# Hybrid SSD and LRU block followed by a product-key expert layer

A Trainium2 kernel in Tile, and a series of changes to it. Each change is traced through the code, then its result is given.

The kernel streams weight tiles from HBM through the `raw` and `hl` rings of four slots each, multiplies them on TensorE into PSUM banks, and finishes the results on ScalarE, VectorE and GpSimd. After the mixer it finds the top experts per token, packs them into per-column lists with one-hot matmuls (`prep`, `l_step`, `l_dec`), and gathers expert rows by indirect DMA. The `u_quad` loop of 25 × 8 slots carries the dense products, and each slot also runs `mid()` for deferred work, `bg_pay` for the background list `bg`, a gate step (in even slots from 22, in every slot from 160) and `tick()`. Tile inserts every semaphore from the order in which the code issues its instructions, and hands out slots per tag.

## The inputs

The reference program's inputs, by name, type and shape:

~~~text
x: float32 [1, 256, 2048]
c: float32 [1, 2048]
w_ada: float32 [1, 2048, 12288]
b_ada: float32 [1, 12288]
norm1_g: float32 [1, 2048]
w_in: float32 [1, 2048, 9248]
lru_conv_w: float32 [1, 4, 2048]
lru_conv_b: float32 [1, 2048]
lru_w_a: float32 [1, 16, 128, 128]
lru_b_a: float32 [1, 16, 128]
lru_w_i: float32 [1, 16, 128, 128]
lru_b_i: float32 [1, 16, 128]
lru_lambda: float32 [1, 2048]
ssd_conv_w: float32 [1, 4, 3072]
ssd_conv_b: float32 [1, 3072]
ssd_dt_bias: float32 [1, 32]
ssd_a_log: float32 [1, 32]
ssd_d: float32 [1, 32]
ssd_norm_g: float32 [1, 2048]
w_out: float32 [1, 4096, 2048]
norm2_g: float32 [1, 2048]
peer_w_q: float32 [1, 2048, 2048]
peer_sub_keys: float32 [1, 8, 2, 128, 128]
peer_u: float32 [1, 16384, 2048]
peer_v: float32 [1, 16384, 2048]
final_norm_g: float32 [2048]
~~~

## The kernel

This version passes the check below. Parts that the changes do not touch are left out, as marked.

~~~python
import math
from contextlib import ExitStack
import concourse.bass as bass
import concourse.tile as tile
from concourse import mybir
from concourse._compat import with_exitstack
FT = mybir.dt.float32
FR = mybir.dt.float32r
F16 = mybir.dt.float16
F8 = mybir.dt.float8e4
U32 = mybir.dt.uint32
I32 = mybir.dt.int32
AF = mybir.ActivationFunctionType
OP = mybir.AluOpType
AX = mybir.AxisListType
T = 256
D = 2048
KD = D // 128
EPS = 1e-6
NE = 73
JD = 28
J1 = 128 - JD
E1 = J1 * 128
GSCALE = 4096.0
JA = 48
GA, GB = 14, 15
GL = GA + GB
NQD = 2 * GL
NF = 4
NRAW = 4
NHL = 4
GD = 3
ADA_SSD, ADA_LRU, ADA_OUT = 0.65, 1.1, 0.74
N0 = 12
NQ = 4
NG = 8
ETILES = [72]
# ... lines 38 to 45 left out
KORDER = list(range(16, 32)) + list(range(16))
COLS = {}
# ... lines 48 to 53 left out
NCOL = _off
@with_exitstack
def hybrid_kernel(ctx, tc, xT, cols, w_ada, w_in, lru_w, w_o1, w_o2, w_q, keys, u_t, v_t, fng, out):
# ... lines 57 to 59 left out
    const = ctx.enter_context(tc.tile_pool(name="const", bufs=1))
    psum = ctx.enter_context(tc.tile_pool(name="psum", bufs=1, space=bass.MemoryType.PSUM))
    wp = ctx.enter_context(tc.tile_pool(name="wp", bufs=1))
    keep = ctx.enter_context(tc.tile_pool(name="keep", bufs=1))
    mixs = ExitStack()
    mix = mixs.enter_context(tc.tile_pool(name="mix", bufs=1))
    def bank(n):
        return psum.tile([128, 512], FT, name=f"b{n}")
    pair = keep.tile([128, 8, 256], FT, name="X01")
    def xbuf(i):
        return pair[:, 4 * i:4 * i + 4] if i < 2 else keep.tile([128, 4, 256], FT, name=f"X{i}")
    def bc(ap, *shape):
        return ap.to_broadcast(list(shape))
    cc = const.tile([128, NCOL], FT, name="cc")
    sp.dma_start(cc, cols)
    def col(name, i=0, n=1):
        o, w = COLS[name]
        return cc[:, o + i:o + i + n]
    ident = const.tile([128, 128], FT, name="ident")
    mask = mix.tile([128, 128], FT, name="mask")
    ones = const.tile([128, 128], FT, name="ones")
    epsc = const.tile([128, 48], FT, name="epsc")[:, 0:1]
# ... lines 82 to 111 left out
    def issue_dma():
        n = st["dma"]
        if n < len(items):
            raws[n] = wp.tile([128, 1024], FT, name="raw", bufs=NRAW)
# ... lines 116 to 120 left out
    def issue_split():
        n = st["split"]
        if n < len(items):
            r = raws.pop(n)
            t = wp.tile([128, 2, 1024], FR, name="hl", bufs=NHL)
# ... lines 126 to 130 left out
    def issue_lo(keep):
        while len(los) > keep:
            t, r = los.pop(0)
            dve.tensor_sub(t[:, 1], r, t[:, 0].bitcast(FT))
            issue_dma()
    def take():
        n = st["use"]
        st["use"] += 1
        return hls.pop(n)
    bg, bg2, stages, credit = [], [], [[] for _ in range(12)], [0.0]
    def defer(f, d=0):
        stages[d].append(f)
    def mid():
        fs = stages.pop(0)
        stages.append([])
        for f in fs:
            f()
# ... lines 148 to 155 left out
    def bg_pay(c):
        credit[0] = min(credit[0] + c, 6.0)
        n = 0
        while bg and bg[0][2] <= credit[0]:
            if bg[0][0] and n and not (n == 1 and len(bg[0]) > 3):
                break
            n += 1
            credit[0] -= bg[0][2]
            bg_pop()
    def bg_flush():
        while bg or bg2 or any(stages):
            bg_pop()
            mid()
# ... lines 169 to 182 left out
    cact = const.tile([128, 16], FT, name="cact")
    act.activation(cact, col("c", 0, 16), AF.Silu)
    lsp = mix.tile([128, 16], FT, name="lsp")
    lspn = mix.tile([128, 16], FT, name="lspn")
    tq = mix.tile([128, 5, 16], FT, name="tq")
# ... lines 188 to 192 left out
    nega = mix.tile([128, 16], FT, name="nega")[:, 0:1]
    act.activation(nega, col("alog"), AF.Exp)
    dve.tensor_scalar(nega, nega, -1.0, None, op0=OP.mult)
    mod = const.tile([128, 6, 16], FT, name="mod")
    ar, aw = {}, {}
    n_a = 64
    cz = mix.tile([128, 16, 32], FT, name="cz", tag="acsr")
    pool.memset(cz, 0.0)
    dve.tensor_copy(cz[:, :, 0], cact)
    arow = keep.tile([128, 2, 512], FT, name="X2")
    def ada_load(n):
        if n < n_a:
# ... lines 205 to 207 left out
            ar[n] = mix.tile([128, 2, 512], FT, name="adw", tag=tag, bufs=3 if tag == "aa" else 1)
# ... lines 209 to 226 left out
        def cols_pe():
            p = bank(6 + sec)
            for i in range(4):
                pe.matmul(p[:, i:i + 1], a[:, i * 128:(i + 1) * 128], ones[:, 0:1], start=True, stop=True)
            defer(lambda: ada_fin(q, sec, p))
# ... lines 232 to 247 left out
    xx = mix.tile([128, 2, 16, 256], FT, name="xx", tag="Y1")
# ... lines 249 to 257 left out
    rstd1 = mix.tile([128, 256], FT, name="rstd1", tag="rs")
# ... lines 259 to 263 left out
    hT = keep.tile([128, 16, 2, 256], FR, name="H")
    b0 = {}
    def w_pass(q, n, done=None, late=False):
        w = take()
        for i in range(2):
# ... lines 269 to 309 left out
    def ada_dma():
        n = ada["dma"]
        if n < len(adq):
            s, h, k = adq[n]
            adr[n] = mix.tile([128, 1024], FT, name="adr", bufs=2)
# ... lines 315 to 317 left out
    pedue = []
    def pe_due(slot):
        while pedue and pedue[0][0] <= slot:
            pedue.pop(0)[1]()
    def ada_step(slot):
# ... lines 323 to 327 left out
        if k == 0:
            ada["acc"] = mix.tile([128, 1024], FT, name="adacc", bufs=2)
# ... lines 330 to 335 left out
        if k == 15:
            a = ada["acc"]
            def fin():
                p = bank(ada["bank"])
                for i in range(8):
                    pe.matmul(p[:, i:i + 1], a[:, i * 128:(i + 1) * 128], ones[:, 0:1], start=True, stop=True)
                def add():
                    m = mod[:, s, 8 * h:8 * h + 8]
                    dve.tensor_add(m, p[:, :8], col("b_ada", 16 * s + 8 * h, 8))
                    if s == 3:
                        dve.scalar_tensor_tensor(m, m, 1.0, col("g2", 8 * h, 8), op0=OP.add, op1=OP.mult)
                defer(add)
            pedue.append((slot + 2, fin))
    adt = [0.0]
    def ada_tick(rate, slot):
        adt[0] += rate
        if adt[0] >= 1.0:
            adt[0] -= 1.0
            ada_step(slot)
    y_ssd = None
    y_lru = {}
    L = [f"L{i}" for i in range(8)]
    def conv(o, ps, w, bcol, after=None):
        act.activation(o, ps, AF.Identity, scale=w[3], bias=bcol)
        def taps():
            for d in (1, 2, 3):
                dve.scalar_tensor_tensor(o[:, d:], ps[:, :T - d], w[3 - d], o[:, d:], op0=OP.mult, op1=OP.add)
            if after:
                defer(after)
# ... lines 365 to 369 left out
        def pool_fin():
            pool.tensor_tensor(t, t, x, op=OP.mult)
            pool.tensor_tensor(o, t, x, op=OP.add)
        defer(pool_fin if on_pool else lambda: dve.scalar_tensor_tensor(o, t, 1.0, x, op0=OP.add, op1=OP.mult))
    def split_to(hi, lo, src):
        act.activation(hi, src, AF.Copy)
        dve.tensor_sub(lo, src, hi.bitcast(FT))
    def wide(ps, w, kk, x, k, first=0):
        c = slice(kk * 128, (kk + 1) * 128)
        pe.matmul(ps, w[:, 0, c], x[:, k].rearrange("p a b -> p (a b)"), start=(k == first), stop=False,
                  skip_group_check=True)
        pe.matmul(ps[:, :256], w[:, 1, c], x[:, k, 0], start=False, stop=(k == 15), skip_group_check=True)
    def halves(o, ps):
        act.activation(o, ps[:, 256:], AF.Copy)
        dve.tensor_tensor(o, ps[:, :256], o, op=OP.add)
    def halves_apart(o, ps, then=None):
        act.activation(o, ps[:, 256:], AF.Copy)
        def add():
            dve.tensor_tensor(o, ps[:, :256], o, op=OP.add)
            if then:
                defer(then)
        defer(add)
    S = {}
    acd = ctx.enter_context(tc.tile_pool(name="acd", bufs=1, space=bass.MemoryType.DRAM)).tile(
        [32, T], FT, name="acd")
    hcw = mix.tile([128, 96], FT, name="hcw")
    hcb = mix.tile([128, 24], FT, name="hcb")
    hsng = mix.tile([128, 136], FT, name="hsng")[:, 0:16]
    for o, n, w in ((hcw, "scw", 96), (hcb, "scb", 24), (hsng, "sng", 16)):
        dve.tensor_scalar(o, col(n, 0, w), 0.5, None, op0=OP.mult)
    def dt_evac(ps):
        t1 = mix.tile([128, 4, 256], FT, name="dtt1", tag=L[0])
        t2 = mix.tile([128, 4, 256], FT, name="dtt2", tag=L[1])
# ... lines 403 to 405 left out
        def part(a, b):
            def go():
                for f in ops[a:b]:
                    f()
            return go
# ... lines 411 to 418 left out
        def scan2():
            act.activation(t2[:, 2, :128], acs[:, :128], AF.Exp, scale=-1.0, bias=acs[:, 127:128])
            defer(lambda: dve.tensor_mul(t2[:, 2, :128], t2[:, 2, :128], o[:, :128]))
# ... lines 422 to 426 left out
        def cols_ew():
            S["cols"] = mix.tile([128, 8, 32], FT, name="scols")[:, 0:5]
            act.activation(S["cols"], S["pc"], AF.Copy)
# ... lines 430 to 433 left out
    def r_load(n):
        if n < 16:
            S["R"] = mix.tile([128, 512], FT, name="rb", tag="acsr")
            act.dma_start(S["R"], bass.AP(tensor=acd.tensor, offset=acd.offset + n * 512, ap=[[0, 128], [1, 512]]))
    def ssd_steps(g):
        h0 = 8 * g
        xs, zs, B, C = S["xs"], S["zs"], S["BC"][:, 0], S["BC"][:, 1]
        M, CE, Y, Z = {}, {}, {}, {}
# ... lines 442 to 446 left out
        def a_ew():
            cl = S["cols"]
            Z["xdt"] = mix.tile([128, 2, 512], FT, name="xdt", tag=L[2])
            Z["xs"] = mix.tile([128, 2, 512], FT, name="xdest", tag=L[4])
# ... lines 451 to 461 left out
        def b_ew():
            Z["t"] = t = mix.tile([128, 3, 128], FT, name="cbt", tag=L[5])
# ... lines 464 to 466 left out
        def st_pe():
            Z["st"] = bank(6)
            pe.matmul(Z["st"], Z["t"][:, 2], Z["xs"][:, 0], start=True, stop=True)
        def st_ew():
            act.activation(Z["xs"][:, 1], Z["st"], AF.Copy)
        def r_ew(m):
            cl = S["cols"]
            rv = S["R"].rearrange("p (h c l) -> p h c l", h=2, c=2)
            if m % 2 == 0:
                Z["D"] = mix.tile([128, 2, 512], FT, name="Dm", tag="aa", bufs=3)
# ... lines 477 to 486 left out
        def m_ew(m):
            dve.tensor_tensor(M[m], M[m], bc(Z["t"][:, None, 0:2], 128, 2, 2, 128), op=OP.mult)
            pool.tensor_tensor(CE[m], CE[m], bc(C[:, None, 128:], 128, 2, 128), op=OP.mult)
# ... lines 490 to 497 left out
        def y_ew(m):
            if m == 0:
                Z["y"] = mix.tile([128, 4, 256], FT, name="yv", tag=L[0])
                Z["sq"] = mix.tile([128, 4, 256], FT, name="sqv", tag=L[1])
# ... lines 502 to 504 left out
            def sq():
                act.activation(Z["sq"][:, m], y, AF.Square)
                if m:
                    defer(lambda: pool.tensor_tensor(Z["sq"][:, 0], Z["sq"][:, 0], Z["sq"][:, m], op=OP.add))
            defer(sq)
        def h_pe():
            Z["h"] = bank(6)
            pe.matmul(Z["h"][:, :256], ones, Z["sq"][:, 0], start=True, stop=True)
        def h_ew():
            Z["rs"] = rs = mix.tile([128, 256], FT, name="rstd", tag="rs")
# ... lines 515 to 520 left out
            def hi():
                for m in range(2):
                    act.activation(o[m][:, :, 0], sq[:, 2 * m:2 * m + 2], AF.Copy)
            def lo():
                for m in range(2):
                    dve.tensor_sub(o[m][:, :, 1], sq[:, 2 * m:2 * m + 2], o[m][:, :, 0].bitcast(FT))
# ... lines 527 to 547 left out
    LR = {"w": {}, "gg": {}}
    def lru_gates(b, i):
        h = 4 * b + i
        xc = LR["xc"][:, i]
        Z = {}
# ... lines 553 to 558 left out
        def g_ew():
            if i == 0:
                LR.update(a=xbuf(0),
                          m=xbuf(1),
                          gx=keep.tile([128, 4, 256], FT, name="X2"))
# ... lines 564 to 569 left out
    def lru_scan(b):
        def s1():
            LR["h"] = hh = keep.tile([128, 4, 256], FT, name="X3")
# ... lines 573 to 576 left out
            def s2():
                dve.scalar_tensor_tensor(m, hh, 1.0, m, op0=OP.add, op1=OP.mult)
            def s3():
                act.activation(m, m, AF.Sqrt)
                pool.tensor_tensor(gx, gx, m, op=OP.mult)
            defer(s2)
            defer(s3, 1)
        def s4():
            for i in range(4):
                dve.tensor_tensor_scan(LR["h"][:, i], LR["a"][:, i], LR["gx"][:, i], 0.0,
                                       op0=OP.mult, op1=OP.add)
        return [(None, s1, 0), (None, lambda: defer(s4, 1), 0)]
    def lru_out(b):
        t = LR["gg"][b]
        def o1():
            act.activation(t, t, AF.Gelu_apprx_tanh)
            pool.tensor_tensor(t, t, LR["h"], op=OP.mult)
        def o2():
            for q in range(2):
                n = 2 * b + q
                y_lru[n] = mix.tile([128, 2, 2, 256], FR, name="ylru", tag=L[n])
                act.activation(y_lru[n][:, :, 0], t[:, 2 * q:2 * q + 2], AF.Copy)
            def lo():
                for q in range(2):
                    y = y_lru[2 * b + q]
                    dve.tensor_sub(y[:, :, 1], t[:, 2 * q:2 * q + 2], y[:, :, 0].bitcast(FT))
# ... lines 603 to 605 left out
    def lru_w_load():
        nonlocal nw
        if nw < 16:
            t = mix.tile([128, 2, 128], FT, name="wai", bufs=2)
# ... lines 610 to 612 left out
    def evac(e, ps):
        nonlocal y_ssd
        if e == 72:
            y_ssd = mix.tile([128, 16, 2, 256], FR, name="yssd", tag="Y1")
            S["BCs"] = mix.tile([128, 2, 2, 256], FT, name="BCs", tag=L[6])
            S["tmp"] = mix.tile([128, 4, 256], FT, name="stmp", tag=L[7])
            S["nt"] = 0
            dt_evac(ps)
        elif e >= 48:
            after = None
            if e >= 64:
                g = e % 4
                if e < 68:
                    S["BC"] = S["BCs"][:, g % 2]
                    for n, t in enumerate(("xs", "zs")):
                        S[t] = (mix.tile([128, 4, 256], FT, name=t) if g == 3 else
# ... lines 629 to 645 left out
        elif e >= 16:
            b, i = divmod(e - 16, 4)
            if i == 0:
                LR["xc"] = mix.tile([128, 4, 256], FT, name="xct", tag="aa", bufs=3)
# ... lines 650 to 653 left out
        else:
            b, i = divmod(e, 4)
            if i == 0:
                LR["gg"][b] = mix.tile([128, 4, 256], FT, name="ggt", tag=(L[3], L[7], L[6], "aa")[b],
# ... lines 658 to 703 left out
    def x_load(i):
        x2[i] = xbuf(i)
        sp.dma_start(x2[i], xT[:, 4 * i:4 * i + 4, :])
    ssq = mix.tile([128, 256], FT, name="ssq", tag="acsr")
    x2d = ctx.enter_context(tc.tile_pool(name="x2d", bufs=1, space=bass.MemoryType.DRAM)).tile(
        [T, D], FT, name="x2d")
    def x2_evac(k, o, sq):
        xk = x2[k // 4][:, k % 4]
        dve.scalar_tensor_tensor(xk, o, mod[:, 2, k:k + 1], xk, op0=OP.mult, op1=OP.add)
        act.activation(sq, xk, AF.Square)
    def x2_rows(tb, q):
        P = {}
# ... lines 716 to 720 left out
        def r_ew():
            t = mix.tile([128, 512], FT, name="xrow", tag="aa", bufs=3)
            act.activation(t, P[0], AF.Copy)
            sp.dma_start(x2d[tb * 128:(tb + 1) * 128, q * 512:(q + 1) * 512], t)
        return r_pe, r_ew, 0
    h2 = keep.tile([128, 16, 2, 256], FR, name="H")
    sh = mix.tile([128, 4, 2], FR, name="sh", tag="tq")
# ... lines 728 to 735 left out
    def shift():
        act.activation(sh[:, :, 0], mod[:, 4, 0:4], AF.Copy)
        dve.tensor_sub(sh[:, :, 1], mod[:, 4, 0:4], sh[:, :, 0].bitcast(FT))
    def sqo(d):
        return mix.tile([128, 256], FT, name="sqo", tag=("xs", "zs")[d % 2])
# ... lines 741 to 835 left out
    rstd2 = mix.tile([128, 256], FT, name="rstd2", tag="rs")
# ... lines 837 to 852 left out
    def h2_t(n):
        if n < 16:
            k = horder[n]
            if k % 4 == 0:
                ht[k // 4] = mix.tile([128, 4, 256], FT, name="adr", bufs=2)
# ... lines 858 to 866 left out
    def q_pass(q):
        w = [take() for _ in range(NQ // 2)]
        for k in range(4 * q, 4 * q + 4):
            q_part(pq, w, k, range(NQ), 4, 15)
    def split2():
        for _ in range(NQ // 2):
            issue_split()
        issue_lo(0)
    h2_t(0)
    h2_t(1)
    for n, k in enumerate(horder):
        t = ht[k // 4][:, k % 4]
        if n % 2 and n > 4:
            act.activation(t, t, AF.Identity, scale=mod[:, 3, k:k + 1], bias=mod[:, 4, k:k + 1])
            act.activation(h2[:, k, 0], t, AF.Copy)
            h2_t(n + 2)
            dve.tensor_sub(h2[:, k, 1], t, h2[:, k, 0].bitcast(FT))
        else:
            act.activation(h2[:, k, 0], t, AF.Identity, bias=mod[:, 4, k:k + 1])
            if n > 4:
                h2_t(n + 2)
            dve.scalar_tensor_tensor(h2[:, k, 1], t, mod[:, 4, k:k + 1], h2[:, k, 0].bitcast(FT),
                                     op0=OP.add, op1=OP.subtract)
            if n <= 4:
# ... lines 891 to 900 left out
    pr = ctx.enter_context(tc.tile_pool(name="pr", bufs=1))
    tk = pr.tile([128, 8192], FT, name="tk")
    s1 = ctx.enter_context(tc.tile_pool(name="s1", bufs=1))
# ... lines 904 to 914 left out
    qT = pr.tile([128, 16, 256], FT, name="qT", tag="W0")
    kT = pr.tile([128, 16, 128], FT, name="kT", tag="W1")
    sp.dma_start(kT, keys)
    split2()
    split2()
    sub = [tk[:, i * 2048:(i + 1) * 2048].rearrange("p (a b) -> p a b", a=16) for i in range(2)]
    big = [tk[:, 4096 + i * 2048:4096 + (i + 1) * 2048] for i in range(2)]
    TK = []
    for tb in range(2):
        a = s1.tile([128, 2128 if tb == 0 else 1800], FT, name=f"ts{tb}")
        TK.append(dict(v16=a[:, 0:256].rearrange("p (e k) -> p e k", e=16),
                       xf=a[:, 256:512].rearrange("p (e k) -> p e k", e=16),
                       tv=a[:, 512:640].rearrange("p (h k) -> p h k", h=8),
                       kf=a[:, 640:896].rearrange("p (s h k) -> p s h k", s=2, h=8),
                       ij=a[:, 896:1152].rearrange("p (s h k) -> p s h k", s=2, h=8),
                       sm=a[:, 1152:1160],
# ... lines 931 to 933 left out
    ohr = s1.tile([128, 2048], FT, name="ohr")
    adga = ohr[:, 0:512]
    ohbs = [ohr[:, 512 + 8 * JD * i:512 + 8 * JD * (i + 1)].bitcast(F16).rearrange("p (t s j) -> p t s j", t=NG, s=2)
            for i in range(3)]
    iota = ohr[:, 1664:1680]
    iT = ohr[:, 1680:1808].bitcast(F16)
    jT = ohr[:, 1808:1936].bitcast(F16)
    tcon = ohr[:, 1936:1968].bitcast(F16).rearrange("p (f a b) -> p f a b", f=2, a=2)
    pool.iota(iota, pattern=[[1, 16]], base=0, channel_multiplier=0, allow_small_or_imprecise_dtypes=True)
    for i in range(2):
        pool.iota(tcon[:, 0, i], pattern=[[128, 16]], base=0, channel_multiplier=0,
                  allow_small_or_imprecise_dtypes=True)
        pool.memset(tcon[:, 1, i], 256.0 + 128.0 * i)
    tab = keep.tile([128, 1024], FT, name="X3")
    eV, gT = tab[:, 0:256].bitcast(U32), tab[:, 256:512]
    LV = tab[:, 512:512 + 8 * GL].bitcast(U32).rearrange("p (b g m) -> p b g m", b=2, g=4)
    LW = tab[:, 512 + 8 * GL:512 + 16 * GL].bitcast(U32).rearrange("p (b g m) -> p b g m", b=2, g=4)
    vx = pr.tile([128, D], FT, name="vx")
    S0 = pr.tile([128, D], FT, name="S0")
    lsm = pr.tile([128, 96], FT, name="lsm")
    iotac, wA, flag, cg = lsm[:, 0:32], lsm[:, 32:64], lsm[:, 64:72], lsm[:, 72:80].rearrange("p (s g) -> p s g", s=2)
    pool.iota(iotac, pattern=[[1, 32]], base=32, channel_multiplier=0, allow_small_or_imprecise_dtypes=True)
    EA, EB = JA * 128, (J1 - JA) * 128
    for i, x in enumerate((EA, EB)):
        for g in range(4):
            pool.memset(cg[:, i, g:g + 1], float(32 * g * x))
    LS = {}
    def list_tile():
        x = s1.tile([128, 2128], FT, name="lists", tag="ts0")
        LS["fld"] = x[:, 0:512].bitcast(F16).rearrange("p (f t) -> p f t", f=NF)
        LS["q16"], LS["m16"] = x[:, 512:640].bitcast(F16), x[:, 640:768].bitcast(F16)
        LS["iota16"], LS["iotam"] = x[:, 768:832].bitcast(F16), x[:, 832:848].bitcast(F16)
        o = 848
        for i in range(2):
            LS["E", i] = x[:, o:o + 4 * GL].bitcast(F16).rearrange("p (t m) -> p t m", t=NG)
            o += 4 * GL
            LS["mv", i] = x[:, o:o + 4 * NF * GL].bitcast(F16).rearrange("p (t f m) -> p t f m", t=NG, f=NF)
            o += 4 * NF * GL
        assert o <= 2016
        LS["eg"] = x[:, 848:848 + 8 * JD].bitcast(F16).rearrange("p (n t j) -> p n t j", n=2, t=NG)
        pool.iota(LS["iota16"], pattern=[[1, 128]], base=0, channel_multiplier=0,
                  allow_small_or_imprecise_dtypes=True)
        pool.iota(LS["iotam"], pattern=[[1, 32]], base=0, channel_multiplier=0,
                  allow_small_or_imprecise_dtypes=True)
    two = keep.tile([128, 8, 256], FT, name="two", tag="X01")
    ohs = two[:, :4].rearrange("p a b -> p (a b)").bitcast(F8).rearrange("p (n t i) -> p n t i", n=4, t=NG)
    ads = two[:, 4:]
    gbk = [6, 7]
    def gbank():
        gbk.append(gbk.pop(0))
        return bank(gbk[-1])
    NEG = -3.0e38
    def sub_steps(hq):
        P = {}
        def s_pe():
            for tb in range(2):
                P[tb] = b = gbank()
                for i in range(4):
                    e = 4 * hq + i
                    pe.matmul(b[:, i * 128:(i + 1) * 128], qT[:, e, tb * 128:(tb + 1) * 128], kT[:, e, :],
                              start=True, stop=True)
        def s_ew():
            for tb in range(2):
                act.activation(sub[tb][:, 4 * hq:4 * hq + 4, :],
                               P[tb].rearrange("p (a b) -> p a b", a=4), AF.Copy)
# ... lines 999 to 1006 left out
        def top1(e):
            return lambda: top(lambda t: TK[t]["v16"], lambda t: TK[t]["x16"], lambda t: sub[t][:, e, :], e)
# ... lines 1009 to 1016 left out
        def top2(h):
            return lambda: top(lambda t: TK[t]["tv"], lambda t: TK[t]["tp"],
                               lambda t: big[t].rearrange("p (h a) -> p h a", h=8)[:, h, :], h)
        return ([(s_pe, s_ew, 0.0), (None, None, 2.6)] + [(None, top1(4 * hq + i), 2.1) for i in range(4)]
                + [(None, mkcand, 1.4)] + [(None, top2(2 * hq + i), 3.5) for i in range(2)])
    def fin_steps():
        P = {}
# ... lines 1024 to 1033 left out
        def expo():
            for tb in range(2):
                act.activation(TK[tb]["tv"], TK[tb]["tv"], AF.Exp)
# ... lines 1037 to 1044 left out
        def oh_v(s):
            return sub[s].rearrange("p a b -> p (a b)").rearrange("p (h r k) -> p h r k", h=8, r=16)
# ... lines 1047 to 1055 left out
        def dec_b(tb, s, u):
            hs = slice(4 * u, 4 * u + 4)
            return lambda: dve.tensor_reduce(TK[tb]["ij"][:, s, hs], oh_v(s)[:, hs], axis=AX.X, op=OP.add)
        def t_pe():
            for tb in range(2):
                P[tb] = p = gbank()
                k = TK[tb]
                for i, src in enumerate((k["ij"][:, 0], k["ij"][:, 1], k["tv"])):
                    pe.transpose(p[:, i * 128:(i + 1) * 128], src.rearrange("p h k -> p (h k)"), ident)
        tt = tk[:, 4096:].rearrange("p (n t) -> p n t", n=16)
        lo3 = ohs[:, 2:4].rearrange("p n t i -> p (n t i)").bitcast(F16)
        tri, oneh, V = lo3[:, 0:128], lo3[:, 128:256], [lo3[:, 256 * i:256 * (i + 1)] for i in (1, 2, 3)]
        def t_ew():
            list_tile()
            sq.update(first=True, lists=True)
            fld = LS["fld"]
            dve.memset(oneh, 1.0)
            pool.affine_select(tri, oneh, pattern=[[1, 128]], compare_op=OP.is_gt, fill=0.0,
                               base=0, channel_multiplier=-1)
            for tb in range(2):
                p = P[tb]
                s = slice(tb * 128, (tb + 1) * 128)
                e = tt[:, 0, s]
                act.activation(jT[:, s], p[:, 128:256], AF.Copy)
                act.activation(iT[:, s], p[:, 0:128], AF.Copy)
                act.activation(e, p[:, 0:128], AF.Copy)
                act.activation(gT[:, s], p[:, 256:384], AF.Copy)
                act.activation(fld[:, 2, s], p[:, 256:384], AF.Copy, scale=GSCALE)
                dve.scalar_tensor_tensor(eV[:, s], p[:, 128:256], 128.0, e, op0=OP.mult, op1=OP.add)
# ... lines 1085 to 1088 left out
            dve.tensor_tensor(V[1], V[2], V[0], op=OP.subtract)
            dve.memset(tt[:, 1], 1.0)
            dve.memset(tt[:, 1].rearrange("p (b t) -> p b t", t=32)[:, :, 0:1], 0.0)
        def p_pe():
            for i in range(2):
                P[i] = p = gbank()
                pe.matmul(p[:, 0:256], tri, V[i], start=True, stop=True)
                pe.matmul(p[:, 256:512], oneh, V[i], start=True, stop=True)
        def p_ew():
            for i in range(2):
                p, n, inc = P[i], tt[:, 2 + i], tt[:, 4 + i]
                act.activation(n, p[:, 256:512], AF.Copy)
                dve.tensor_tensor_scan(inc, tt[:, 1], n, 0.0, op0=OP.mult, op1=OP.add)
                dve.tensor_tensor(n, inc, n, op=OP.subtract)
                dve.tensor_tensor(tt[:, 6 + i], p[:, 0:256], n, op=OP.add)
            for f, x in enumerate((iT, jT)):
                v = lambda y: y.rearrange("p (b t) -> p b t", t=32)
                dve.tensor_tensor(v(LS["fld"][:, f]), v(x),
                                  bc(tcon[:, f].rearrange("p a b -> p (a b)")[:, None, :], 128, 8, 32), op=OP.add)
        def p_ew2():
            pa, pb, pos, pu = tt[:, 6], tt[:, 7], tt[:, 8], tt[:, 9].bitcast(U32)
            mu, qu, qf, x = tt[:, 10].bitcast(U32), tt[:, 11].bitcast(U32), tt[:, 12], tt[:, 13]
            dve.tensor_tensor(pos, pa, V[0], op=OP.mult)
            dve.scalar_tensor_tensor(x, pb, 128.0 * GA, V[1], op0=OP.add, op1=OP.mult)
            dve.tensor_tensor(pu, pos, x, op=OP.add)
            dve.tensor_scalar(mu, pu, 7, None, op0=OP.logical_shift_right)
            dve.tensor_scalar(qu, pu, 127, None, op0=OP.bitwise_and)
            dve.tensor_copy(LS["m16"], mu)
            dve.tensor_copy(qf, qu)
            dve.scalar_tensor_tensor(pos, pa, 128.0 * GA, V[0], op0=OP.is_ge, op1=OP.mult)
            dve.scalar_tensor_tensor(x, V[2], -1.0, pos, op0=OP.add, op1=OP.subtract)
            dve.scalar_tensor_tensor(LS["q16"], x, 1000.0, qf, op0=OP.mult, op1=OP.add)
            dve.scalar_tensor_tensor(x, pb, 128.0 * GB, V[1], op0=OP.is_ge, op1=OP.mult)
            dve.tensor_tensor(x, x, pos, op=OP.add)
        def p_ew3():
            dve.tensor_tensor(gT, gT, tt[:, 13], op=OP.mult)
            for i, g in enumerate((GA, GB)):
                dve.tensor_reduce(flag[:, 1 + i:2 + i], tt[:, 4 + i], axis=AX.X, op=OP.max)
                dve.tensor_scalar(flag[:, 3 + i:4 + i], flag[:, 1 + i:2 + i], 128.0 * g, None, op0=OP.is_gt)
            dve.tensor_tensor(flag[:, 0:1].bitcast(U32), flag[:, 3:4], flag[:, 4:5], op=OP.max)
        dec = []
        for tb, sl in ((0, 0), (0, 1), (1, 0), (1, 1)):
            dec.append([(None, dec_a(tb, sl, u), 1.6) for u in range(2)])
            dec.append([(None, dec_b(tb, sl, u), 1.2) for u in range(2)])
        order = [dec[i] for i in (0, 2, 1, 4, 3, 6, 5, 7)]
        return ([(None, soft, 2.0), (None, expo, 0.5), (None, soft2, 1.5)] + [x for d in order for x in d]
                + [(None, None, 5.0), (None, None, 4.0), (t_pe, t_ew, 2.0), (None, None, 1.0), (p_pe, p_ew, 1.5),
                   (None, p_ew2, 1.0)]
                + [(None, lambda: [prep() for _ in range(2)], 2.0)]), [(None, p_ew3, 1.0), (None, first_rows, 0)]
    def q_evac(e, p):
        if e < NQ:
            act.activation(qT[:, e, :], p, AF.Identity, bias=shq[:, e:e + 1])
            dve.tensor_add(qT[:, e, :], qT[:, e, :], pf[e // 2][:, (e % 2) * 256:(e % 2) * 256 + 256])
        else:
            halves(qT[:, e, :], p)
        if e % 4 == 3:
            bg.extend([(None, None, 1.6)] * (e == 3) + sub_steps(e // 4))
        if e == 15:
            f1, f2 = fin_steps()
            bg.extend(f1)
            bg.extend(l_step(0, n) for n in range(5))
            bg.extend(f2)
            bg.extend(l_step(0, n) for n in range(5, 16))
            bg.append((None, lambda: (l_dec(0), open_sparse()), 2.0))
            bg.extend(l_step(1, n) for n in range(16))
            bg.append((None, lambda: (l_dec(1), sq.update(lists=False)), 2.0))
            bg.extend(g_step(n) for n in range(32))
    gt = {"n": 0, "ld": 0, "fin": 0, "hold": []}
    sq = {"n": 0, "it": 0, "w": 0, "g": 0, "made": 0, "on": False, "lists": False, "first": False, "stored": False,
          "ready": 0, "all": 0}
    def gate2_load():
        n = gt["ld"]
        gt["ld"] += 1
        if n < 64:
            q, k = divmod(n, 16)
            gt[n] = ads[:, 2 * (n % 2):2 * (n % 2) + 2].rearrange("p a b -> p (a b)")
            sp.dma_start(gt[n], w_ada[k * 128:(k + 1) * 128, 5 * D + q * 512:5 * D + (q + 1) * 512])
    def gate2_tick():
        n = gt["n"]
        q, k = divmod(n, 16)
        if n >= 64 or sq["first"] or (k == 0 and gt["fin"] < q - 1):
            return
        if n == 0:
            gate2_load()
        gate2_load()
        w = gt.pop(n)
        if k == 0:
            gt["a"] = pr.tile([128, 512], FT, name="adgx", tag="xt") if q % 2 else adga
            dve.tensor_scalar(gt["a"], w, cact[:, 0:1], None, op0=OP.mult)
        else:
            dve.scalar_tensor_tensor(gt["a"], w, cact[:, k:k + 1], gt["a"], op0=OP.mult, op1=OP.add)
        gt["n"] += 1
        if k == 15:
            a = gt["a"]
            P = {}
            def fin():
                gt["fin"] += 1
                P[0] = p = gbank()
                for i in range(4):
                    pe.matmul(p[:, i:i + 1], a[:, i * 128:(i + 1) * 128], ones[:, 0:1], start=True, stop=True)
            def add():
                dve.tensor_add(mod[:, 5, 4 * q:4 * q + 4], P[0][:, :4], col("b_ada", 80 + 4 * q, 4))
            if sq["on"]:
                gt["hold"].append((fin, add, 0.3))
            else:
                pedue.append((gt["slot"] + 2, lambda: (fin(), defer(add))))
    for e in range(NQ):
        defer(lambda e=e: q_evac(e, pq[e // 2][:, (e % 2) * 256:(e % 2) * 256 + 256]), e // 2)
    for e in range(NQ, 16):
        p = bank((4, 5, 2)[(e - NQ) % 3])
        tile_h2(p, 1.5, first=4 if e == NQ else 0)
        defer(lambda e=e, p=p: q_evac(e, p))
# ... lines 1201 to 1204 left out
    def prep():
# ... lines 1206 to 1209 left out
        if tb is None:
            s = slice(n * NG, (n + 1) * NG)
            o = ohbs[n % 3]
            dve.tensor_tensor(a, bc(LS["iota16"][:, None, :], 128, NG, 128), bc(iT[:, s, None], 128, NG, 128),
                              op=OP.is_equal, saturate=False)
            e = LS["eg"][:, n % 2]
            dve.tensor_tensor(e, bc(LS["iota16"][:, None, J1:], 128, NG, JD),
                              bc(jT[:, s, None], 128, NG, JD), op=OP.is_equal)
            dve.tensor_tensor(o, bc(e[:, :, None, :], 128, NG, 2, JD),
                              bc(LS["fld"][:, 2:4, s].rearrange("p f t -> p t f")[:, :, :, None], 128, NG, 2, JD),
                              op=OP.mult)
        else:
            s = slice(tb * 128 + n * NG, tb * 128 + (n + 1) * NG)
            e, o = LS["E", n % 2], LS["mv", n % 2]
            dve.tensor_tensor(a, bc(LS["iota16"][:, None, :], 128, NG, 128), bc(LS["q16"][:, s, None], 128, NG, 128),
                              op=OP.is_equal, saturate=False)
            dve.tensor_tensor(e, bc(LS["iotam"][:, None, :GL], 128, NG, GL), bc(LS["m16"][:, s, None], 128, NG, GL),
                              op=OP.is_equal)
            dve.tensor_tensor(o, bc(e[:, :, None, :], 128, NG, NF, GL),
                              bc(LS["fld"][:, :, s].rearrange("p f t -> p t f")[:, :, :, None], 128, NG, NF, GL),
                              op=OP.mult)
        gpend.append((a, o))
    def l_step(tb, n):
        def l_pe():
            a, o = gpend.pop(0)
            if n == 0:
                lb[tb] = bank(3)[:, :4 * NF * GL].rearrange("p (b f) -> p b f", b=4)
            for t in range(NG):
                pe.matmul(lb[tb][:, n // 4], a[:, t], o[:, t].rearrange("p f m -> p (f m)"),
                          start=(n % 4 == 0 and t == 0), stop=(n % 4 == 3 and t == NG - 1), skip_group_check=True)
        def l_ew():
            if n < 14:
                prep()
            elif tb == 0:
                prep()
            elif n == 15:
                for _ in range(3):
                    prep()
        return l_pe, l_ew, 1.3
    def l_dec(tb):
        p = lb[tb].rearrange("p b (f m) -> p b f m", f=NF)
        w = ohr[:, 1184:1184 + 16 * GL]
        def r(i, u=True):
            y = w[:, 4 * GL * i:4 * GL * (i + 1)]
            return (y.bitcast(U32) if u else y).rearrange("p (g m) -> p g m", g=4)
        u0, u1, t0, t1 = (r(i) for i in range(4))
        i0, j0, e, x = u0, u1, r(2, False), r(3, False)
        dve.tensor_copy(u0, p[:, :, 0])
        dve.tensor_copy(u1, p[:, :, 1])
        act.activation(LG[:, tb], p[:, :, 2], AF.Copy)
        dve.tensor_scalar(t0, u0, 7, None, op0=OP.logical_shift_right)
        dve.tensor_scalar(i0, u0, 127, None, op0=OP.bitwise_and)
        dve.tensor_scalar(t1, u1, 7, None, op0=OP.logical_shift_right)
        dve.tensor_scalar(j0, u1, 127, None, op0=OP.bitwise_and)
        dve.scalar_tensor_tensor(LC[:, tb], t1, 16.0, t0, op0=OP.mult, op1=OP.add)
        dve.scalar_tensor_tensor(e, j0, 128.0, i0, op0=OP.mult, op1=OP.add)
        dve.tensor_scalar(x, LC[:, tb], 1.0, float(1 << 22), op0=OP.is_lt, op1=OP.mult)
        dve.tensor_tensor(e, e, x, op=OP.add)
        dve.tensor_copy(LV[:, tb], e)
        for i, (a, b, x1, o) in enumerate(((0, GA, EA, 0), (GA, GL, EB, EA))):
            dve.scalar_tensor_tensor(x[:, :, a:b], LC[:, tb, :, a:b], float(x1), e[:, :, a:b], op0=OP.mult, op1=OP.add)
            dve.scalar_tensor_tensor(LW[:, tb, :, a:b], x[:, :, a:b], float((128 * tb - 32) * x1 - o),
                                     bc(cg[:, i, :, None], 128, 4, b - a), op0=OP.add, op1=OP.add)
        dve.tensor_tensor(LG[:, tb], p[:, :, 3], LG[:, tb], op=OP.add)
    def g_step(n):
        P = {}
        def g_pe():
            a, o = gpend.pop(0)
            P[0] = pv = gbank()[:, :NG * JD].rearrange("p (t j) -> p t j", t=NG)
            for t in range(NG):
                for i in range(2):
                    pe.matmul(pv[:, t], a[:, t], o[:, t, i], start=(i == 0), stop=(i == 1))
        def g_ew():
            if not Wt:
                Wt.extend(pr.tile([128, JD // 2, 256], FT, name="Wt", tag=f"W{b}") for b in range(2))
            if n < 29:
                prep()
            for b in range(2):
                j = slice(b * JD // 2, (b + 1) * JD // 2)
                act.activation(Wt[b][:, :, n * NG:(n + 1) * NG].rearrange("p j t -> p t j"), P[0][:, :, j],
                               AF.Copy, scale=1.0 / GSCALE)
        return g_pe, g_ew, 1.5
    dram = ctx.enter_context(tc.tile_pool(name="ad", bufs=1, space=bass.MemoryType.DRAM))
    ads2 = [dram.tile([T, x], FT, name=f"ad{i}") for i, x in enumerate((EA, EB))]
    g2d = dram.tile([1, D], FT, name="g2d")
    def u_quad(n, pay):
        ps = [bank((2 * n + tb) % 3) for tb in range(2)]
        for kp in range(8):
# ... lines 1298 to 1305 left out
            if kp == 7:
                t = keep.tile([128, 2, 512], FT, name="X2")
                for tb in range(2):
                    act.activation(t[:, tb], ps[tb], AF.Copy)
                def store():
                    a, j = (ads2[0], n) if 4 * n < JA else (ads2[1], n - JA // 4)
                    (act if n == J1 // 4 - 1 else sp).dma_start(
                        a[:, j * 512:(j + 1) * 512].rearrange("(b p) e -> p b e", b=2), t)
                    sq["stored"] = n == J1 // 4 - 1
                defer(store)
            issue_split()
            mid()
            bg_pay(pay)
            it = 8 * n + kp
            sq["at"] = it
            if not sq["on"]:
                pe_due(it)
            elif not sq["lists"]:
                while gt["hold"]:
                    bg.insert(0, gt["hold"].pop(0))
            if it >= 22 and it % 2 == 0 or it >= 160:
                gt["slot"] = it
                gate2_tick()
            tick()
    NW = 3
    adf = [a.rearrange("t (e o) -> (t e) o", o=1) for a in ads2]
    vf = v_t.rearrange("j i d -> (j i) d")
    Wz = pr.tile([128, NW, 4, 32], FT, name="Wz")
    LG = pr.tile([128, 2, 4, GL], FT, name="LG")
    LC = pr.tile([128, 2, 4, GL], FT, name="LC")
    pool.memset(wA, 0.0)
    quads = ([(0, m) for m in range(GA)] + [(1, m) for m in range(GL)] + [(0, m) for m in range(GA, GL)])
    free, buf, wt, late = [], {}, {}, []
    def add_row(x):
        pool.memset(x, 0.0)
        free.append(x)
    def v_feed(k=99):
        while free and k and sq["g"] < 4 * NQD:
            q, g = divmod(sq["g"], 4)
            tb, m = quads[q]
            if sq["lists"] and tb:
                return
            x = buf[sq["g"]] = free.pop(0)
            pool.indirect_dma_start(x, None, vf, bass.IndirectOffsetOnAxis(ap=LV[:, tb, g, m:m + 1], axis=0),
                                    bounds_check=E1 - 1, oob_is_err=False)
            sq["g"] += 1
            k -= 1
    def w_feed(k=99):
        while k and sq["w"] < 4 * min(NQD, sq["n"] + 4):
            n = sq["w"]
            q, g = divmod(n, 4)
            tb, m = quads[q]
            i = int(m >= GA)
            if i and not sq["stored"] or sq["lists"] and tb:
                return
            pool.indirect_dma_start(wA[:, n % 32:n % 32 + 1], None, adf[i],
                                    bass.IndirectOffsetOnAxis(ap=LW[:, tb, g, m:m + 1], axis=0),
                                    bounds_check=T * (EA, EB)[i] - 1, oob_is_err=False)
            sq["w"] += 1
            wt[q] = sq["it"]
            k -= 1
    def w_make():
        q = sq["made"]
        if q >= NQD or q > sq["n"] + 1 or sq["w"] < 4 * q + 4 or sq["it"] < wt[q] + 3:
            return
        sq["made"] += 1
# ... lines 1372 to 1378 left out
    def v_quad(q):
        tb, m = quads[q]
        a, b = (0, GA) if tb == 0 and m < GA else (GA, GL) if tb == 0 else (0, GL)
        if m == a:
            for c in range(4):
                sb[c] = bank(4 + c)
        for c in range(4):
            for g in range(4):
                pe.matmul(sb[c][32 * g:32 * g + 32, :], Wz[:, q % NW, g], buf[4 * q + g][:, c * 512:(c + 1) * 512],
                          start=(m == a), stop=(m == b - 1), skip_group_check=True)
        free.extend(buf.pop(4 * q + g) for g in range(4))
        if m == b - 1:
            if b == GA:
                for c in range(4):
                    act.activation(S0[:, c * 512:(c + 1) * 512], sb[c], AF.Copy)
            else:
                for c in range(4):
                    merge(tb, c, sb[c])
    def sparse():
        q = sq["n"]
        if q >= NQD:
            return
        while sq["made"] <= q:
            sq["it"] += 3
            w_feed()
            w_make()
# ... lines 1405 to 1410 left out
    def first_rows():
        for x in range(4):
            add_row(tk[:, x * D:(x + 1) * D])
        add_row(s1.tile([128, D], FT, name="vq4", tag="ts1"))
        add_row(vx)
    def open_sparse():
        gbk[:] = [3]
        sq.update(on=True, first=False, all=8 * NU - sq["at"] - 1 + 4 * JD)
        for _ in range(6):
            w_feed(1)
            v_feed(1)
    def tick():
        if not sq["on"]:
            return
        sq["it"] += 1
        sq["tk"] = n = sq.get("tk", 0) + 1
        w_feed()
        w_make()
        v_feed()
        q = sq["n"]
        if (q < (NQD - 2) * (n - 3) // (sq["all"] - 3) and sq["made"] > q
                and sq["g"] >= 4 * q + 4 and not (q == GA + GL - 1 and sq.get("rows", n) > n - 8)):
            sparse()
# ... lines 1434 to 1437 left out
    def u_slot(jj):
        p = bank(jj % 2)
        tile_h2(p, after=tick)
        def ev():
            if not xt:
                xt.append(pr.tile([128, 2, 256], FT, name="xt"))
# ... lines 1444 to 1446 left out
            def gelu():
                act.activation(t, t, AF.Gelu_apprx_tanh)
                defer(lambda: dve.tensor_tensor(w, w, t, op=OP.mult))
            defer(gelu)
        defer(ev)
    def wsplit():
        n = vst["q"]
        if n < len(vq):
            h, jj = vq[n]
            b, r = divmod(jj, JD // 2)
            if n == 0:
                xw.append(keep.tile([128, 2, 2, 256], FR, name="X2"))
# ... lines 1459 to 1483 left out
    rf = const.tile([128, 2, 5], FT, name="rf")
    def rows_load(n):
        if n == 0:
            R["t"] = keep.tile([128, 4, D], FT, name="H")
# ... lines 1488 to 1521 left out
    NU = J1 // 4
    for n in range(NU):
# ... lines 1524 to 1526 left out
        if n == NU - 1:
# ... lines 1528 to 1531 left out
            g2r = pr.tile([128, 512], FT, name="g2r", tag="xt")[:16, :128]
            act.activation(g2r, g2p, AF.Copy)
            sp.dma_start(g2d.rearrange("o (k p) -> (o k) p", p=128), g2r)
            add_row(s1.tile([128, D], FT, name="vq5", tag="ohr"))
            add_row(keep.tile([128, D], FT, name="vq6", tag="X01"))
# ... lines 1537 to 1541 left out
    def spill():
        x = R["t"][:, 2]
        sl = pr.tile([128, 512], FT, name="sl", tag="xt")
# ... lines 1545 to 1597 left out
def _layout(inp):
    import numpy as np
    def a(n):
        return np.asarray(inp[n])
    def colmaj(v):
        v = np.asarray(v)
        return v.reshape(-1, 128).T
    def pad128(v):
        o = np.zeros((128, 1), np.float32)
        o[:v.shape[0], 0] = v
        return o
    C = np.ascontiguousarray
# ... lines 1610 to 1640 left out
def kernel(**inputs):
# ... lines 1642 to 1647 left out
    args = {k[3:]: nc.dram_tensor(k, v.shape, _mybir.dt.from_np(v.dtype), kind="ExternalInput").ap()
            for k, v in arrays.items()}
    o = nc.dram_tensor("out_0", (T, D), FT, kind="ExternalOutput").ap()
# ... lines 1651 to 1657 left out
~~~

## The check

Each version is built for the chip and then run in the instruction-level simulator with its race detector on. The run must end, and the outputs must be finite and agree with the reference within bounds. A version can fail by a data race (a PSUM bank conflict among them), a semaphore race, a deadlock, NaN or inf, wrong values, a read of memory that it has not written, or a refusal by the build. The simulator fills memory that was never written with NaN and refuses most reads of bytes that still belong to an earlier tile. Tile gives a tile its slot at its first write; tiles of one tag take their slots in the order in which the code first writes them, while other ready work may be reordered; a deadlock over slots is found when the kernel is built.

## Change 1, to the kernel above

~~~diff
--- before.py
+++ after.py
@@ -921,7 +921,7 @@
     big = [tk[:, 4096 + i * 2048:4096 + (i + 1) * 2048] for i in range(2)]
     TK = []
     for tb in range(2):
-        a = s1.tile([128, 2128 if tb == 0 else 1800], FT, name=f"ts{tb}")
+        a = s1.tile([128, 2016 if tb == 0 else 1800], FT, name=f"ts{tb}")
         TK.append(dict(v16=a[:, 0:256].rearrange("p (e k) -> p e k", e=16),
                        xf=a[:, 256:512].rearrange("p (e k) -> p e k", e=16),
                        tv=a[:, 512:640].rearrange("p (h k) -> p h k", h=8),
@@ -948,8 +948,6 @@
     eV, gT = tab[:, 0:256].bitcast(U32), tab[:, 256:512]
     LV = tab[:, 512:512 + 8 * GL].bitcast(U32).rearrange("p (b g m) -> p b g m", b=2, g=4)
     LW = tab[:, 512 + 8 * GL:512 + 16 * GL].bitcast(U32).rearrange("p (b g m) -> p b g m", b=2, g=4)
-    vx = pr.tile([128, D], FT, name="vx")
-    S0 = pr.tile([128, D], FT, name="S0")
     lsm = pr.tile([128, 96], FT, name="lsm")
     iotac, wA, flag, cg = lsm[:, 0:32], lsm[:, 32:64], lsm[:, 64:72], lsm[:, 72:80].rearrange("p (s g) -> p s g", s=2)
     pool.iota(iotac, pattern=[[1, 32]], base=32, channel_multiplier=0, allow_small_or_imprecise_dtypes=True)
@@ -959,7 +957,7 @@
             pool.memset(cg[:, i, g:g + 1], float(32 * g * x))
     LS = {}
     def list_tile():
-        x = s1.tile([128, 2128], FT, name="lists", tag="ts0")
+        x = s1.tile([128, 2016], FT, name="lists", tag="ts0")
         LS["fld"] = x[:, 0:512].bitcast(F16).rearrange("p (f t) -> p f t", f=NF)
         LS["q16"], LS["m16"] = x[:, 512:640].bitcast(F16), x[:, 640:768].bitcast(F16)
         LS["iota16"], LS["iotam"] = x[:, 768:832].bitcast(F16), x[:, 832:848].bitcast(F16)
@@ -1333,6 +1331,8 @@
     Wz = pr.tile([128, NW, 4, 32], FT, name="Wz")
     LG = pr.tile([128, 2, 4, GL], FT, name="LG")
     LC = pr.tile([128, 2, 4, GL], FT, name="LC")
+    S0 = pr.tile([128, D], FT, name="S0")
+    vx = pr.tile([128, D], FT, name="vx")
     pool.memset(wA, 0.0)
     quads = ([(0, m) for m in range(GA)] + [(1, m) for m in range(GL)] + [(0, m) for m in range(GA, GL)])
     free, buf, wt, late = [], {}, {}, []
~~~

The change narrows the `ts0` tile and the `lists` tile on its tag from 2128 to 2016 columns, and moves the `pr.tile` calls for `vx` and `S0` to after `LC`. Two things are to be checked: whether every view cut from `ts0` and `lists` ends within 2016 columns, and whether `vx` and `S0` are bound before `first_rows` and `v_quad` use them.

The `TK` loop cuts the same views for both values of `tb`, from the same name `a`. For `tb == 1` that tile has 1800 columns, a width the diff leaves alone and within which the passing version keeps these views; the printed ones end at `a[:, 1152:1160]`. In `list_tile`, `LS["iotam"]` ends at column 848. Each of two passes then adds `4 * GL` = 116 columns for `E` and `4 * NF * GL` = 464 for `mv`, so `o` ends at 848 + 2 × 580 = 2008. `LS["eg"]` stops at 848 + 224 = 1072. All of it lies within 2016, which `assert o <= 2016` also demands.

`def first_rows` and `def v_quad` stand below `LC`, and the two moved lines stand between `LC` and those definitions. A function cannot be called before its `def` has run, so `vx` and `S0` are bound at every call. Each has a tag of its own name with `bufs=1`. Its slot is taken at the first write, `pool.memset(x, 0.0)` for `vx` and `act.activation(S0[:, c * 512:(c + 1) * 512], sb[c], AF.Copy)` for `S0`, and neither line moves.

Verdict: it passes the check.

Result: the version passed the check.

## Change 2, on top of change 1

~~~diff
--- before.py
+++ after.py
@@ -1246,12 +1246,14 @@
         return l_pe, l_ew, 1.3
     def l_dec(tb):
         p = lb[tb].rearrange("p b (f m) -> p b f m", f=NF)
-        w = ohr[:, 1184:1184 + 16 * GL]
-        def r(i, u=True):
-            y = w[:, 4 * GL * i:4 * GL * (i + 1)]
+        w = LS["mv", 0].rearrange("p t f m -> p (t f m)").bitcast(FT)
+        v = LS["mv", 1].rearrange("p t f m -> p (t f m)").bitcast(FT)
+        def r(x, i, u=True):
+            y = x[:, 4 * GL * i:4 * GL * (i + 1)]
             return (y.bitcast(U32) if u else y).rearrange("p (g m) -> p g m", g=4)
-        u0, u1, t0, t1 = (r(i) for i in range(4))
-        i0, j0, e, x = u0, u1, r(2, False), r(3, False)
+        u0, u1, i0, t0 = (r(w, i) for i in range(4))
+        j0, t1 = r(v, 0), r(v, 1)
+        e, x = r(v, 2, False), r(v, 3, False)
         dve.tensor_copy(u0, p[:, :, 0])
         dve.tensor_copy(u1, p[:, :, 1])
         act.activation(LG[:, tb], p[:, :, 2], AF.Copy)
~~~

The change moves the scratch of `l_dec` from `ohr` to `LS["mv", 0]` and `LS["mv", 1]`, and gives `i0`, `j0`, `e` and `x` slices of their own. Two things are to be checked: whether the eight slices of `4 * GL` words fit inside the two `mv` buffers, and whether no `mv` entry in `gpend` still awaits its matmuls when `l_dec` writes there.

One `mv` buffer holds 8 × 4 × 29 = 928 F16 elements, which `.bitcast(FT)` views as 464 words. Four slices of `4 * GL` = 116 words fill exactly 464, in `w` and in `v`, so all eight slices fit.

`prep` is called twice before `l_step(0, 0)`, and `l_ew` calls it once in each of the sixteen steps of `tb` 0: `if n < 14` covers fourteen and `elif tb == 0` two. Of these 18 entries in `gpend`, `l_pe` pops 16. The two left are for `l_step(1, 0)` and `l_step(1, 1)`, in `LS["mv", 0]` and `LS["mv", 1]`. `bg` holds `l_dec(0)` ahead of those steps, so its scratch replaces both waiting operands.

Slice 2 of `v` is `e`, for a filled entry the fp32 integer `j0` × 128 + `i0`. From 8192 to 16383 its lowest five bits are bits 10 to 14 of the word. Where all five are set, the low F16 half is an infinity. `e` covers `t` = 4 and 5 of `LS["mv", 1]`, so the matmuls of `l_step(1, 1)` read nonfinite operands.

Verdict: it produces NaN or inf.

Result: the version produced NaN or inf.

~~~text
NonfiniteError: lists_10471 has 41 nonfinite elements, 0.2761314655172414%
~~~

## Change 3, on top of change 1

~~~diff
--- before.py
+++ after.py
@@ -1116,10 +1116,11 @@
             dve.scalar_tensor_tensor(pos, pa, 128.0 * GA, V[0], op0=OP.is_ge, op1=OP.mult)
             dve.scalar_tensor_tensor(x, V[2], -1.0, pos, op0=OP.add, op1=OP.subtract)
             dve.scalar_tensor_tensor(LS["q16"], x, 1000.0, qf, op0=OP.mult, op1=OP.add)
-            dve.scalar_tensor_tensor(x, pb, 128.0 * GB, V[1], op0=OP.is_ge, op1=OP.mult)
+        def p_ew3():
+            pos, x = tt[:, 8], tt[:, 9]
+            dve.scalar_tensor_tensor(x, tt[:, 7], 128.0 * GB, V[1], op0=OP.is_ge, op1=OP.mult)
             dve.tensor_tensor(x, x, pos, op=OP.add)
-        def p_ew3():
-            dve.tensor_tensor(gT, gT, tt[:, 13], op=OP.mult)
+            dve.tensor_tensor(gT, gT, x, op=OP.mult)
             for i, g in enumerate((GA, GB)):
                 dve.tensor_reduce(flag[:, 1 + i:2 + i], tt[:, 4 + i], axis=AX.X, op=OP.max)
                 dve.tensor_scalar(flag[:, 3 + i:4 + i], flag[:, 1 + i:2 + i], 128.0 * g, None, op0=OP.is_gt)
@@ -1151,7 +1152,7 @@
             bg.extend(l_step(1, n) for n in range(16))
             bg.append((None, lambda: (l_dec(1), sq.update(lists=False)), 2.0))
             bg.extend(g_step(n) for n in range(32))
-    gt = {"n": 0, "ld": 0, "fin": 0, "hold": []}
+    gt = {"n": 0, "ld": 0, "fin": 0}
     sq = {"n": 0, "it": 0, "w": 0, "g": 0, "made": 0, "on": False, "lists": False, "first": False, "stored": False,
           "ready": 0, "all": 0}
     def gate2_load():
@@ -1178,18 +1179,13 @@
         gt["n"] += 1
         if k == 15:
             a = gt["a"]
-            P = {}
             def fin():
                 gt["fin"] += 1
-                P[0] = p = gbank()
+                p = gbank()
                 for i in range(4):
                     pe.matmul(p[:, i:i + 1], a[:, i * 128:(i + 1) * 128], ones[:, 0:1], start=True, stop=True)
-            def add():
-                dve.tensor_add(mod[:, 5, 4 * q:4 * q + 4], P[0][:, :4], col("b_ada", 80 + 4 * q, 4))
-            if sq["on"]:
-                gt["hold"].append((fin, add, 0.3))
-            else:
-                pedue.append((gt["slot"] + 2, lambda: (fin(), defer(add))))
+                defer(lambda: dve.tensor_add(mod[:, 5, 4 * q:4 * q + 4], p[:, :4], col("b_ada", 80 + 4 * q, 4)))
+            pedue.append((gt["slot"] + 2, fin))
     for e in range(NQ):
         defer(lambda e=e: q_evac(e, pq[e // 2][:, (e % 2) * 256:(e % 2) * 256 + 256]), e // 2)
     for e in range(NQ, 16):
@@ -1255,10 +1251,10 @@
         dve.tensor_copy(u0, p[:, :, 0])
         dve.tensor_copy(u1, p[:, :, 1])
         act.activation(LG[:, tb], p[:, :, 2], AF.Copy)
+        dve.tensor_scalar(i0, u0, 127, None, op0=OP.bitwise_and)
         dve.tensor_scalar(t0, u0, 7, None, op0=OP.logical_shift_right)
-        dve.tensor_scalar(i0, u0, 127, None, op0=OP.bitwise_and)
+        dve.tensor_scalar(j0, u1, 127, None, op0=OP.bitwise_and)
         dve.tensor_scalar(t1, u1, 7, None, op0=OP.logical_shift_right)
-        dve.tensor_scalar(j0, u1, 127, None, op0=OP.bitwise_and)
         dve.scalar_tensor_tensor(LC[:, tb], t1, 16.0, t0, op0=OP.mult, op1=OP.add)
         dve.scalar_tensor_tensor(e, j0, 128.0, i0, op0=OP.mult, op1=OP.add)
         dve.tensor_scalar(x, LC[:, tb], 1.0, float(1 << 22), op0=OP.is_lt, op1=OP.mult)
@@ -1316,11 +1312,8 @@
             bg_pay(pay)
             it = 8 * n + kp
             sq["at"] = it
-            if not sq["on"]:
+            if not sq["lists"]:
                 pe_due(it)
-            elif not sq["lists"]:
-                while gt["hold"]:
-                    bg.insert(0, gt["hold"].pop(0))
             if it >= 22 and it % 2 == 0 or it >= 160:
                 gt["slot"] = it
                 gate2_tick()
~~~

The change moves the last mask computation from `p_ew2` to `p_ew3`, sends all gate `fin` calls through `pedue` while `sq["lists"]` is false, and reorders the shifts and masks in `l_dec`. Two things are to be checked: whether `V[1]` still holds its mask when `p_ew3` reads it, and whether `u0` and `u1` hold the full fields when `t0` and `t1` are taken.

`V[1]` is written in `t_ew`, in the bytes of `ohs[:, 2:4]`, and `p_ew3` now reads it after two `prep` calls and five `l_step` entries. There it enters only the factor on `gT`. In `l_dec`, `i0` is `u0` itself and `j0` is `u1`, so with the masks first the shifts by 7 give `t0` = `t1` = 0: a fault. Both places touch values, and a build that cannot end computes none.

The gate decides. `open_sparse` sets `gbk[:] = [3]`, so `g_pe` and `fin` share tag `b3`, one slot. Group four closes at slot 22 + 2 × 63 = 148 or later, and `sq["first"]` halts groups until `open_sparse`, and behind it `bg` holds 16 `l_step` and 32 `g_step` entries, at most one a slot. In 48 slots the gate takes 24 steps or more while groups remain, and a group has 16, so a `fin` falls among the `g_step` entries. There `bg_pay` issues `g_pe`, then `pe_due` issues `fin`, while `g_ew` is left to the next `mid()`.

`fin` waits for `g_ew` to free `b3`. `g_ew` follows the activation of `issue_split` on ScalarE. That waits for one of four `hl` slots, freed by matmuls that follow `fin` on TensorE. The circle is closed.

Verdict: it deadlocks.

Result: the version deadlocked.

~~~text
DeadlockException: Deadlock detected!
Tile b3_12797 (needed by I-12798, InstMatmult from kernel.py::1186) is waiting for a slot of tag 'b3' (without tag= or offset=, a tile's tag is its name) of pool 'psum' (bufs=1); all of that tag's slots are held by b3_12780.
Tile hl_12817 (needed by I-12818, InstActivation from kernel.py::126) is waiting for a slot of tag 'hl' (without tag= or offset=, a tile's tag is its name) of pool 'wp' (bufs=4); all of that tag's slots are held by hl_12631, hl_12668, hl_12749, hl_12775.
Tile raw_12860 (needed by I-12861, InstDMACopy from kernel.py::119) is waiting for a slot of tag 'raw' (without tag= or offset=, a tile's tag is its name) of pool 'wp' (bufs=4); all of that tag's slots are held by raw_12671, raw_12752, raw_12778, raw_12820.
[cut]
~~~

## Change 4, on top of change 1

~~~diff
--- before.py
+++ after.py
@@ -1151,7 +1151,7 @@
             bg.extend(l_step(1, n) for n in range(16))
             bg.append((None, lambda: (l_dec(1), sq.update(lists=False)), 2.0))
             bg.extend(g_step(n) for n in range(32))
-    gt = {"n": 0, "ld": 0, "fin": 0, "hold": []}
+    gt = {"n": 0, "ld": 0, "fin": 0}
     sq = {"n": 0, "it": 0, "w": 0, "g": 0, "made": 0, "on": False, "lists": False, "first": False, "stored": False,
           "ready": 0, "all": 0}
     def gate2_load():
@@ -1178,18 +1178,13 @@
         gt["n"] += 1
         if k == 15:
             a = gt["a"]
-            P = {}
             def fin():
                 gt["fin"] += 1
-                P[0] = p = gbank()
+                p = gbank()
                 for i in range(4):
                     pe.matmul(p[:, i:i + 1], a[:, i * 128:(i + 1) * 128], ones[:, 0:1], start=True, stop=True)
-            def add():
-                dve.tensor_add(mod[:, 5, 4 * q:4 * q + 4], P[0][:, :4], col("b_ada", 80 + 4 * q, 4))
-            if sq["on"]:
-                gt["hold"].append((fin, add, 0.3))
-            else:
-                pedue.append((gt["slot"] + 2, lambda: (fin(), defer(add))))
+                defer(lambda: dve.tensor_add(mod[:, 5, 4 * q:4 * q + 4], p[:, :4], col("b_ada", 80 + 4 * q, 4)))
+            pedue.append((gt["slot"] + 2, fin))
     for e in range(NQ):
         defer(lambda e=e: q_evac(e, pq[e // 2][:, (e % 2) * 256:(e % 2) * 256 + 256]), e // 2)
     for e in range(NQ, 16):
@@ -1255,10 +1250,10 @@
         dve.tensor_copy(u0, p[:, :, 0])
         dve.tensor_copy(u1, p[:, :, 1])
         act.activation(LG[:, tb], p[:, :, 2], AF.Copy)
+        dve.tensor_scalar(i0, u0, 127, None, op0=OP.bitwise_and)
         dve.tensor_scalar(t0, u0, 7, None, op0=OP.logical_shift_right)
-        dve.tensor_scalar(i0, u0, 127, None, op0=OP.bitwise_and)
+        dve.tensor_scalar(j0, u1, 127, None, op0=OP.bitwise_and)
         dve.tensor_scalar(t1, u1, 7, None, op0=OP.logical_shift_right)
-        dve.tensor_scalar(j0, u1, 127, None, op0=OP.bitwise_and)
         dve.scalar_tensor_tensor(LC[:, tb], t1, 16.0, t0, op0=OP.mult, op1=OP.add)
         dve.scalar_tensor_tensor(e, j0, 128.0, i0, op0=OP.mult, op1=OP.add)
         dve.tensor_scalar(x, LC[:, tb], 1.0, float(1 << 22), op0=OP.is_lt, op1=OP.mult)
@@ -1316,11 +1311,8 @@
             bg_pay(pay)
             it = 8 * n + kp
             sq["at"] = it
-            if not sq["on"]:
+            if not sq["lists"]:
                 pe_due(it)
-            elif not sq["lists"]:
-                while gt["hold"]:
-                    bg.insert(0, gt["hold"].pop(0))
             if it >= 22 and it % 2 == 0 or it >= 160:
                 gt["slot"] = it
                 gate2_tick()
~~~

The change removes `gt["hold"]`, sends every gate `fin` through `pedue` with `pe_due` called while `sq["lists"]` is false, and puts each mask before its shift in `l_dec`. Two things are to be checked: whether `u0` and `u1` hold the full fields when the shifts into `t0` and `t1` read them, and whether every `fin` gets a usable bank and runs before `mod[:, 5]` is read.

In `l_dec`, `i0, j0, e, x = u0, u1, r(2, False), r(3, False)` makes `i0` the words of `u0` and `j0` those of `u1`. Masked with 127 first, both are below 128 when the shifts by 7 read them, so `t0` and `t1` become 0. That is a fault in values, met only after a build.

`open_sparse` sets `gbk[:] = [3]`, so `g_pe` and `fin` share tag `b3`, one slot. Group four closes at slot 22 + 2 × 63 = 148 or later, and `sq["first"]` halts groups until `open_sparse`, and behind it `bg` holds 16 `l_step` and 32 `g_step` entries, at most one a slot. In 48 slots the gate takes 24 steps or more while groups remain, and a group has 16, so a `fin` falls among the `g_step` entries. There `bg_pay` issues `g_pe`, and `pe_due` issues `fin` before `mid()` has run `g_ew`.

`fin` waits for `g_ew` to free the slot. On ScalarE the activation of `issue_split` precedes `g_ew`. It waits for one of four `hl` slots. The matmuls that free one follow `fin` on TensorE. The circle is closed.

Verdict: it deadlocks.

Result: the version deadlocked.

~~~text
DeadlockException: Deadlock detected!
Tile b3_12797 (needed by I-12798, InstMatmult from kernel.py::1185) is waiting for a slot of tag 'b3' (without tag= or offset=, a tile's tag is its name) of pool 'psum' (bufs=1); all of that tag's slots are held by b3_12780.
Tile hl_12817 (needed by I-12818, InstActivation from kernel.py::126) is waiting for a slot of tag 'hl' (without tag= or offset=, a tile's tag is its name) of pool 'wp' (bufs=4); all of that tag's slots are held by hl_12631, hl_12668, hl_12749, hl_12775.
Tile raw_12860 (needed by I-12861, InstDMACopy from kernel.py::119) is waiting for a slot of tag 'raw' (without tag= or offset=, a tile's tag is its name) of pool 'wp' (bufs=4); all of that tag's slots are held by raw_12671, raw_12752, raw_12778, raw_12820.
[cut]
~~~
